# A change to a kernel

A Trainium2 kernel in Tile. Each change is traced through the code before it is run; then its result is given, and at the end why.

## The inputs

From the reference program:

~~~python
D_MODEL = 1024
BATCH = 1
SEQ = 256
DEPTH = 2
MEM_LEN = 256
MLA_HEADS = 8
MLA_NOPE = 64
MLA_ROPE = 32
MLA_V = 64
Q_LORA = 384
KV_LORA = 256
ROPE_THETA = 10000.0
Q_BLOCK = 128
HG_HEADS = 4
HG_KDIM = 128
HG_VDIM = 128
HG_CHUNK = 64
MEM_HEADS = 4
MEM_HDIM = 128
D_FF = 2816
N_BRANCH = 3
NORM_EPS = 1e-6
MLA_QK = MLA_NOPE + MLA_ROPE
HG_K = HG_HEADS * HG_KDIM
HG_V = HG_HEADS * HG_VDIM
MEM_W = MEM_HEADS * MEM_HDIM
IN_SPLITS = (Q_LORA, KV_LORA, MLA_ROPE, HG_K, HG_K, HG_V, HG_V, MEM_W, N_BRANCH * D_MODEL)
D_IN = sum(IN_SPLITS)
CHUNK = 64
MIX_WIDTH = D_MODEL
RWKV_HEADS = 8
RWKV_HEAD_DIM = 64
RWKV_WIDTH = RWKV_HEADS * RWKV_HEAD_DIM
DECAY_LORA = 64
ICL_LORA = 64
GATE_LORA = 128
RWKV_IN = 3 * RWKV_WIDTH + DECAY_LORA + ICL_LORA + GATE_LORA
RET_HEADS = 4
RET_QK_DIM = 64
RET_V_DIM = 128
RET_QK_WIDTH = RET_HEADS * RET_QK_DIM
RET_V_WIDTH = RET_HEADS * RET_V_DIM
RET_IN = 2 * RET_QK_WIDTH + 2 * RET_V_WIDTH
PROJ_WIDTH = RWKV_IN + RET_IN
LN_X_EPS = 64e-5
def setup_inputs(seed=0):
    out = dict(first_inputs(seed))
    for name, value in second_inputs(seed + 1).items():
        if name != "x":
            out[name + "_2"] = value
    return out
def setup_inputs(seed=0):
    import zlib
    import numpy as np
    out = dict(_drawn_inputs(seed))
    spreads = {}
    factors = {'q_lat_norm': 8.0,
     'kv_lat_norm': 6.675,
     'hg_out_norm': 3.937,
     'mem_norm': 8.0,
     'ffn2_norm': 2.922,
     'k_k_2': 3.215,
     'ln_x_b_2': 8.0}
    for name, (base, spread) in spreads.items():
        noise = np.random.default_rng([zlib.crc32(name.encode()), seed]).standard_normal(out[name].shape)
        drawn = base * np.exp(spread * noise) if base else spread * noise
        out[name] = __import__('jax').numpy.asarray(drawn.astype(out[name].dtype))
    for name, factor in factors.items():
        out[name] = (out[name] * factor).astype(out[name].dtype)
    return out
~~~

## The kernel

This version passes the check below. Parts that the changes do not touch are left out, as marked.

~~~python
import math
from contextlib import ExitStack
import numpy as np
import concourse.bass as bass
import concourse.tile as tile
from concourse import mybir
F32 = mybir.dt.float32
F32R = mybir.dt.float32r
I32 = mybir.dt.int32
U8 = mybir.dt.uint8
AF = mybir.ActivationFunctionType
ALU = mybir.AluOpType
AX = mybir.AxisListType
P = 128
GK = 2
RAWB = 4
HIB = 3
TMPB = {"h": 2, "si": 3, "sq": 1, "ca": 3, "cb": 2, "pt": 2}
def granules(K, cols):
    kt=K//P; out=[]
    for c0,cn in cols:
        for k0 in range(0,kt,GK):
            out.append((c0,cn,k0,min(GK,kt-k0)))
    return out
def pack(w, cols):
    K=w.shape[0]; parts=[]
    for c0,cn,k0,kn in granules(K,cols):
        b=w[k0*P:(k0+kn)*P, c0:c0+cn].reshape(kn,P,cn).transpose(1,0,2)
        parts.append(np.ascontiguousarray(b).reshape(-1))
    return np.concatenate(parts)
LV=[64,32,16,8,4,2,1]
def host_consts1():
    j=np.arange(128)[:,None]; t=np.arange(128)[None,:]
    mats=[(j>t)]
    for H in LV:
# ... lines 36 to 39 left out
    M=np.concatenate([m.astype(np.float32) for m in mats],1)
# ... lines 41 to 45 left out
    causal=np.where(j>=t,0.0,-1e30).astype(np.float32)
    invf=np.float32(10000.0)**(-np.arange(0,32,2,dtype=np.float32)/np.float32(32))
    invf=np.tile(invf.astype(np.float32)[None],(128,1))
    return np.ascontiguousarray(np.concatenate([np.eye(128,dtype=np.float32),M,masks,causal,invf],1))
W_IN_COLS=[(0,384),(384,288),(672,512),(1184,512),(1696,512),(2208,512),(2720,512)]+[(3232+i*512,512) for i in range(6)]
def host_consts2():
    j=np.arange(128)[:,None]; t=np.arange(128)[None,:]; m=63
    f=lambda x:x.astype(np.float32)
    triI=f(j<=t)-f(j<=m)*np.ones((1,128),np.float32); triE=f(j<t)-f(j<=m)*np.ones((1,128),np.float32)
    ch=np.tile(f(j>m),(1,2)); cl=np.tile(f(j<=m),(1,2))
    jj=j%64; tt=np.arange(64)[None,:]
    ic=f(jj==tt)
    lv=[f((jj//(2*mm)==tt//(2*mm))&((jj//mm)%2==0)&((tt//mm)%2==1)) for mm in (1,2,4,8,16,32)]+[f(jj<tt)]
    D=[]
    i256=np.arange(256)[None,:];
    for h in range(4):
        gam=1.0-2.0**(-5-h); d=i256-j
        same=(i256//64)==(j//64); later=(j//64)<(i256//64)
        D.append(np.where(same,gam**np.abs(d),np.where(later,gam**d.clip(0),0.0))*0.125)
    D=np.concatenate(D,1).astype(np.float32)
    f32=np.float32
    inv=(f32(1)/(f32(10000.0)**(np.arange(32,dtype=f32)*(f32(1)/f32(31))))).astype(f32)
    ang=(np.arange(256,dtype=f32)[:,None]*inv[None]).astype(f32).astype(np.float64)
    cs=np.stack([np.cos(ang),np.sin(ang)],1).astype(f32).reshape(2,128,2,32).transpose(1,0,2,3).reshape(128,128)
    fl=np.concatenate([triI,triE,ch,cl]+lv+[ic,D,cs],1).astype(f32)
    st=-(j<t).astype(np.int32); sb=-(jj<tt).astype(np.int32); inc=-(j<=t).astype(np.int32)
    return np.ascontiguousarray(fl), np.ascontiguousarray(np.concatenate([st,inc,sb],1))
W2_COLS=[(1536,256),(512,512),(0,512),(1024,512),(1792,512),(2304,512),(2816,512)]
CDEC=math.exp(-0.5)
W_IN_ORDER=[0,1,2,3,4,5,6, 7,8, 11,12, 9,10]
def pack_win(w):
    cols=[W_IN_COLS[i] for i in W_IN_ORDER]
    return pack(w,cols)
def colpack(v): return np.ascontiguousarray(v.reshape(-1,128).T)
def pack_wout2(w):
    return np.concatenate([pack(w[512:],[(0,512)]),pack(w[512:],[(512,512)]),pack(w[:512],[(0,512)]),pack(w[:512],[(512,512)])])
def rows2(inp,L):
    rr=np.concatenate([inp["k_k_2"][L],inp["k_a_2"][L],inp["r_k_2"][L].reshape(-1),inp["shift_mu_2"][L][:1536],inp["ln_x_w_2"][L],inp["ln_x_b_2"][L]])
    return np.ascontiguousarray(np.tile(rr[None],(128,1)))
def mul_cols(mu):
    o=np.zeros((128,3),np.float32); o[:64,0]=mu[1536:1600]; o[:64,1]=mu[1600:1664]; o[:,2]=mu[1664:1792]; return o
NAMES1 = ["ffn1_norm", "mix_norm", "q_lat_norm", "kv_lat_norm", "hg_out_norm", "mem_norm", "ffn2_norm"]
COLS = {}
_n = 0
for _l in range(2):
    for _k, _w in zip(NAMES1, (8, 8, 3, 2, 1, 8, 8)):
        COLS[_k, _l] = (_n, _w); _n += _w
    for _k in ("ffn1_norm_2", "mix_norm_2", "ffn2_norm_2"):
        COLS[_k, _l] = (_n, 8); _n += 8
    COLS["mul_2", _l] = (_n, 3); _n += 3
COLS["fin", 0] = (_n, 8); _n += 8
NCOL = _n
H512 = [(0, 512), (512, 512)]
UP = [(i * 512, 512) for i in range(11)]
class Krn:
    def __init__(s, tc, ctx):
        s.tc = tc; nc = s.nc = tc.nc
        e = ctx.enter_context
        s.const = e(tc.tile_pool(name="const", bufs=1))
        s.xp = e(tc.tile_pool(name="xp", bufs=1))
        s.rawp = e(tc.tile_pool(name="raw", bufs=RAWB))
        s.hip = e(tc.tile_pool(name="hi", bufs=HIB))
        s.lop = e(tc.tile_pool(name="lo", bufs=HIB))
        s.slp = e(tc.tile_pool(name="slots", bufs=1))
        s.tmp = e(tc.tile_pool(name="tmp", bufs=3))
        s.sm = e(tc.tile_pool(name="sm", bufs=3))
        s.mm = e(tc.tile_pool(name="mm", bufs=3, space=bass.MemoryType.PSUM))
        s.axp = e(tc.tile_pool(name="ax", bufs=3, space=bass.MemoryType.PSUM))
        s.bxp = e(tc.tile_pool(name="bx", bufs=2, space=bass.MemoryType.PSUM))
        s.mhalf = s.const.tile([P, 16], F32, name="mhalf")
        nc.vector.memset(s.mhalf, -0.5)
        s.x = s.const.tile([P, 2, 1024], F32, name="x")
        s.rmem = [None, None]
    def load(s, src, off, n):
        nc=s.nc
        raw=s.first if s.first is not None else s.raw(src[off:off+P*n].rearrange("(p f) -> p f",p=P))
        s.first=None
        hi=s.hip.tile([P,GK*512],F32R,tag="hi",name="hi"); lo=s.lop.tile([P,GK*512],F32R,tag="lo",name="lo")
        nc.scalar.activation(out=hi[:,:n],in_=raw,func=AF.Copy)
        nc.vector.tensor_tensor(out=lo[:,:n],in0=raw,in1=hi.bitcast(F32)[:,:n],op=ALU.subtract)
        return hi,lo
    def raw(s, src, eng=None):
        t=s.rawp.tile([P,GK*512],F32,tag="raw",name="raw"); n=src.shape[1]
        (eng or s.nc.sync).dma_start(out=t[:,:n],in_=src); return t[:,:n]
    def gemm(s, src, off, K, cols, lhs, evict):
        nc=s.nc; kt=K//P
        for ci,(c0,cn) in enumerate(cols):
            ps=[s.mm.tile([P,512],F32,tag="mm",name="mm") for t in range(2)]
            for k0 in range(0,kt,GK):
                kn=min(GK,kt-k0); n=kn*cn
                hi,lo=s.load(src,off,n); off+=P*n
                for t in range(2):
                    for k in range(kn):
                        xh,xl=lhs(k0+k,t)
                        h=hi[:,k*cn:(k+1)*cn]; l=lo[:,k*cn:(k+1)*cn]
                        st=(k0+k==0); en=(k0+k==kt-1)
                        nc.tensor.matmul(ps[t][:,:cn],lhsT=xh,rhs=h,start=st,stop=False)
                        nc.tensor.matmul(ps[t][:,:cn],lhsT=xh,rhs=l,start=False,stop=False)
                        nc.tensor.matmul(ps[t][:,:cn],lhsT=xl,rhs=h,start=False,stop=en)
            for t in range(2): evict(ci,t,ps[t])
        return off
    def new_xT(s):
        s.xh=s.xp.tile([P,8,256],F32R,tag="xh",name="xh"); s.xl=s.xp.tile([P,8,256],F32R,tag="xl",name="xl")
        s.new_r()
    def new_r(s):
        s.ss=s.sm.tile([P,2,2],F32,tag="ss",name="ss")
        s.r=[s.sm.tile([P,1],F32,tag=f"r{t}",name=f"r{t}") for t in range(2)]
    def xpart(s, n, t, gain, square=True, move=True):
        nc=s.nc
        if n==0 and t==0 and move: s.new_xT()
        xs=s.x[:,t,n*512:(n+1)*512]
        if square: s.square(n,t)
        if gain is not None and move: s.xtrans(n,t,gain)
        if square: s.rms(n,t)
    def square(s, n, t):
        nc=s.nc; xs=s.x[:,t,n*512:(n+1)*512]
        sq=s.t("sq")
        nc.scalar.activation(out=sq,in_=xs,func=AF.Square,scale=1.0/32,accum_out=s.ss[:,t,n:n+1])
    def xtrans(s, n, t, gain):
        nc=s.nc; xs=s.x[:,t,n*512:(n+1)*512]
        ps=s.bx([P,4,P])
        for k in range(4): nc.tensor.transpose(ps[:,k,:],xs[:,k*P:(k+1)*P],s.ident)
        for k in range(4):
            kk=4*n+k; g=gain[:,kk:kk+1]; oh=s.xh[:,kk,t*P:(t+1)*P]; ol=s.xl[:,kk,t*P:(t+1)*P]
            nc.scalar.activation(out=oh,in_=ps[:,k,:],func=AF.Copy,scale=g)
            nc.vector.scalar_tensor_tensor(out=ol,in0=ps[:,k,:],scalar=g,in1=oh.bitcast(F32),op0=ALU.mult,op1=ALU.subtract)
    def rms(s,n,t):
        nc=s.nc
        if n==1:
            v=s.sm.tile([P,1],F32,tag="var",name="var")
            nc.vector.tensor_scalar(v,s.ss[:,t,0:1],s.ss[:,t,1:2],1e-6,ALU.add,ALU.add)
            nc.gpsimd.tensor_tensor(out=s.r[t],in0=v,in1=s.mhalf[:,:1],op=ALU.pow)
    def resid(s, scale, gain):
        def ev(ci,t,ps):
            xs=s.x[:,t,ci*512:(ci+1)*512]
            s.nc.vector.scalar_tensor_tensor(out=xs,in0=ps,scalar=scale,in1=xs,op0=ALU.mult,op1=ALU.add)
            s.xpart(ci,t,gain)
        return ev
    def ffn(s, win, wout, gain_next, hook=None):
        nc=s.nc
        xh,xl,r=s.xh,s.xl,s.r
        hTh=[];hTl=[];sil={}
        def lhs(k,t): return xh[:,k,t*P:(t+1)*P],xl[:,k,t*P:(t+1)*P]
        def fin(t,b,si,w):
            h=s.t("h")
            nc.vector.scalar_tensor_tensor(out=h[:,:w],in0=b,scalar=r[t],in1=si,op0=ALU.mult,op1=ALU.mult)
            kn=w//P
            if t==0:
                i=len(hTh); hTh.append(s.sl(2*i,[P,4,256],F32R,"hh")); hTl.append(s.sl(2*i+1,[P,4,256],F32R,"hl"))
            ps=s.bx([P,4,P])
            for k in range(kn): nc.tensor.transpose(ps[:,k,:],h[:,k*P:(k+1)*P],s.ident)
            oh=hTh[-1][:,:kn,t*P:(t+1)*P]; ol=hTl[-1][:,:kn,t*P:(t+1)*P]
            nc.scalar.activation(out=oh,in_=ps[:,:kn,:],func=AF.Copy)
            nc.vector.tensor_tensor(out=ol,in0=ps[:,:kn,:],in1=oh.bitcast(F32),op=ALU.subtract)
        def ev(ci,t,ps):
            if ci==10:
                si=s.t("si")
                nc.scalar.activation(out=si[:,:256],in_=ps[:,:256],func=AF.Silu,scale=r[t])
                fin(t,ps[:,256:512],si[:,:256],256)
            elif ci%2==0:
                sil[t]=s.t("si")
                nc.scalar.activation(out=sil[t],in_=ps,func=AF.Silu,scale=r[t])
            else: fin(t,ps,sil[t],512)
            if hook is not None and t==1: hook(ci)
        s.gemm(win[0],win[1],1024,UP,lhs,ev)
        def lhs2(k,t): return hTh[k//4][:,k%4,t*P:(t+1)*P],hTl[k//4][:,k%4,t*P:(t+1)*P]
        s.gemm(wout[0],wout[1],2816,H512,lhs2,s.resid(0.5,gain_next))
    def sl(s,i,shape,dt=F32,name="slot"):
        return s.slp.tile(shape,dt,tag=f"s{i}",name=name)
    def ax(s,shape):
        return s.axp.tile(shape,F32,tag="ax",name="ax")
    def bx(s,shape):
        return s.bxp.tile(shape,F32,tag="bx",name="bx")
    def t(s,tag):
        return s.tmp.tile([P,512],F32,tag=tag,name=tag,bufs=TMPB[tag])
    def small(s,n,tag="sm"):
        return s.sm.tile([P,n],F32,tag=tag,name=tag)
    def rsq(s,out,ss,n,scale,eps):
        nc=s.nc
        nc.vector.tensor_scalar(out,ss,scale,eps,ALU.mult,ALU.add)
        nc.gpsimd.tensor_tensor(out=out,in0=out,in1=s.mhalf[:,:n],op=ALU.pow)
    def split(s,ps,oh,ol,gain=None):
        nc=s.nc
        if gain is None:
            nc.scalar.activation(out=oh,in_=ps,func=AF.Copy)
            nc.vector.tensor_tensor(out=ol,in0=ps,in1=oh.bitcast(F32),op=ALU.subtract)
        else:
            nc.scalar.activation(out=oh,in_=ps,func=AF.Copy,scale=gain)
            nc.vector.scalar_tensor_tensor(out=ol,in0=ps,scalar=gain,in1=oh.bitcast(F32),op0=ALU.mult,op1=ALU.subtract)
    def trans(s,ps,src):
        s.nc.tensor.transpose(ps,src,s.ident)
    def setup1b(s,consts,pos,hlb):
        nc=s.nc; c=s.const1; d=s.nc.scalar
        raw=s.raw
        st=raw(consts[:,128:1152]); s.M=c.tile([P,9*128],F32R,name="M"); nc.vector.tensor_copy(s.M[:,:1024],st)
        yield
        st=raw(consts[:,1152:2176]); nc.vector.tensor_copy(s.M[:,1024:],st[:,:128])
        s.hmask=c.tile([P,7,128],U8,name="hmask"); nc.vector.tensor_copy(s.hmask,st[:,128:].rearrange("p (a b) -> p a b",a=7))
        yield
        st=raw(consts[:,2176:2320])
        s.causal=c.tile([P,128],F32,name="causal"); nc.gpsimd.tensor_copy(s.causal,st[:,:128])
        invf=st[:,128:144]
        pi=c.tile([P,2],I32,name="posi"); d.dma_start(out=pi,in_=pos)
        pf=c.tile([P,2],F32,name="posf"); nc.vector.tensor_copy(pf,pi)
        ang=c.tile([P,2,2,16],F32,name="ang"); q=c.tile([P,2,2,16],F32,name="angq")
# ... lines 251 to 254 left out
        for k,sh in ((0,0.0),(1,0.25)):
            nc.vector.tensor_scalar(q[:,:,k],ang[:,:,k],1/(2*math.pi),sh,ALU.mult,ALU.add)
        nc.vector.tensor_scalar(q,q,12582912.0,None,ALU.add)
        nc.vector.tensor_scalar(q,q,12582912.0,None,ALU.subtract)
        for C_ in (C1,C2,C3,C4):
            nc.vector.scalar_tensor_tensor(out=ang,in0=q,scalar=-float(C_),in1=ang,op0=ALU.mult,op1=ALU.add)
        nc.vector.tensor_scalar_add(ang[:,:,1],ang[:,:,1],math.pi/2)
        nc.vector.tensor_scalar(ang,ang,-3.1415925,3.1415925,ALU.max,ALU.min)
        s.sc=c.tile([P,2,2,16],F32,name="sc")
# ... lines 264 to 271 left out
        s.lb=c.tile([P,512],F32,name="lb"); s.omlb=c.tile([P,512],F32,name="omlb")
# ... lines 273 to 276 left out
    def mixer1(s,l,W,G,memd,gain_next):
        nc=s.nc; xh,xl,r=s.xh,s.xl,s.r
        v=nc.vector; a=nc.scalar; g=nc.gpsimd; te=nc.tensor
        def lhs(k,t): return xh[:,k,t*P:(t+1)*P],xl[:,k,t*P:(t+1)*P]
        win,off=W["w_in"]
        def chunk(ci,ev):
            nonlocal off
            off=s.gemm(win,off,1024,[W_IN_COLS[ci]],lhs,lambda _,t,ps:ev(t,ps))
        nr=[s.sm.tile([P,1],F32,tag=f"nr{t}",name="nr") for t in range(2)]
        rh=[s.sm.tile([P,1],F32,tag=f"rh{t}",name="rh") for t in range(2)]
# ... lines 287 to 289 left out
        rq=[s.sm.tile([P,1],F32,tag=f"rq{t}",name="rq") for t in range(2)]
        def ev(t,ps):
            cq=s.t("h"); a.activation(out=cq[:,:384],in_=ps[:,:384],func=AF.Copy,scale=r[t])
            sq=s.t("sq"); ss=s.small(1); a.activation(out=sq[:,:384],in_=cq[:,:384],func=AF.Square,accum_out=ss)
            s.rsq(rq[t],ss,1,1/384,1e-6)
            pt=s.bx([P,4,P])
            for k in range(3): s.trans(pt[:,k],cq[:,k*P:(k+1)*P])
            for k in range(3): s.split(pt[:,k],cqh[:,k,t*P:(t+1)*P],cql[:,k,t*P:(t+1)*P],G["q_lat"][:,k:k+1])
        chunk(0,ev)
        ckv=s.sl(2,[P,2,2,256],F32R,"ckv")
        qsb=s.slp.tile([P,2,9,96],F32,tag="e0",name="qsb")
        g.memset(qsb[:,:,8,0:64],0.0)
        def ev(t,ps):
            ck=s.t("h"); a.activation(out=ck[:,:288],in_=ps[:,:288],func=AF.Copy,scale=r[t])
            sq=s.t("sq"); ss=s.small(1); a.activation(out=sq[:,:256],in_=ck[:,:256],func=AF.Square,accum_out=ss)
            rk=s.small(1,"rk"); s.rsq(rk,ss,1,1/256,1e-6)
            g.tensor_copy(qsb[:,t,8,64:96],ck[:,256:288])
            v.tensor_scalar_mul(ck[:,:256],ck[:,:256],rk)
            pt=s.bx([P,4,P])
            for k in range(2): s.trans(pt[:,k],ck[:,k*P:(k+1)*P])
            for k in range(2): s.split(pt[:,k],ckv[:,0,k,t*P:(t+1)*P],ckv[:,1,k,t*P:(t+1)*P],G["kv_lat"][:,k:k+1])
        chunk(1,ev)
        hqT=s.sl(4,[P,2,4,P],F32,"hqT"); hkT=s.sl(5,[P,2,4,P],F32,"hkT")
        def ev(t,ps):
            q=s.t("h"); a.activation(out=q,in_=ps,func=AF.Silu,scale=r[t])
            pt=s.bx([P,4,P])
            for h in range(4): s.trans(pt[:,h],q[:,h*P:(h+1)*P])
            v.tensor_copy(hqT[:,t],pt)
# ... lines 318 to 335 left out
        qT=s.slp.tile([96,8,256],F32,tag="e1",name="qT"); kT=s.slp.tile([96,8,256],F32,tag="e2",name="kT")
        def ev(ci,t,ps):
            a.activation(out=qsb[:,t,4*ci:4*ci+4,:],in_=ps[:,:384].rearrange("p (h d) -> p h d",h=4),func=AF.Copy,scale=rq[t])
            if ci==1:
                rp=qsb[:,t,:,64:96].rearrange("p h (u d) -> p h u d",u=2)
# ... lines 341 to 347 left out
                for hg in range(2):
                    pt=s.ax([P,4,P])
                    for h in range(4): s.trans(pt[:96,h],qsb[:,t,hg*4+h,:])
                    a.activation(out=qT[:,hg*4:hg*4+4,t*P:(t+1)*P],in_=pt[:96],func=AF.Copy)
                pt=s.ax([P,4,P])
                s.trans(pt[:96,0],qsb[:,t,8,:])
# ... lines 354 to 357 left out
        for p2 in range(2):
            pk=s.ax([P,2,256])
            for pp in range(2):
                p=2*p2+pp
                for k in range(2):
                    h_=hi[:,k*512+p*P:k*512+p*P+P]; l_=lo[:,k*512+p*P:k*512+p*P+P]
                    te.matmul(pk[:,pp],lhsT=h_,rhs=ckv[:,0,k],start=(k==0),stop=False)
                    te.matmul(pk[:,pp],lhsT=h_,rhs=ckv[:,1,k],start=False,stop=False)
                    te.matmul(pk[:,pp],lhsT=l_,rhs=ckv[:,0,k],start=False,stop=(k==1))
            for o in range(2):
                a.activation(out=kT[0:64,4*p2+o:4*p2+o+3:2,:],in_=pk[64*o:64*o+64],func=AF.Copy)
        vs=s.sl(8,[P,2,512],F32,"vs")
        wv,ov=W["w_uv"]
        s.gemm(wv,ov,256,[(0,512)],lambda k,t:(ckv[:,0,k,t*P:(t+1)*P],ckv[:,1,k,t*P:(t+1)*P]),lambda c,t,ps:a.activation(out=vs[:,t],in_=ps,func=AF.Copy))
        oh=s.sl(0,[P,4,256],F32R,"oh"); ol=s.sl(1,[P,4,256],F32R,"ol")
        sc=96.0**-0.5
        for t in range(2):
            po=s.ax([P,8,64])
            lsum=s.sm.tile([P,8],F32,tag="lsum",name="lsum")
            nh=4 if t==0 else 2; w=P*(t+1)
            for h0 in range(0,8,nh):
                pscore=s.ax([P,nh,w])
                for h in range(nh): te.matmul(pscore[:,h],lhsT=qT[:,h0+h,t*P:(t+1)*P],rhs=kT[:,h0+h,:w],start=True,stop=True)
                sm=s.t("ca"); smv=sm.rearrange("p (h k) -> p h k",h=nh)
                if t==1: a.activation(out=smv[:,:,:P],in_=pscore[:,:,:P],func=AF.Copy)
                v.tensor_tensor(out=smv[:,:,w-P:],in0=pscore[:,:,w-P:],in1=s.causal.rearrange("p (o k) -> p o k",o=1).to_broadcast([P,nh,P]),op=ALU.add)
                mx=s.small(4,"mx"); v.tensor_reduce(out=mx[:,:nh],in_=smv,axis=AX.X,op=ALU.max)
# ... lines 385 to 388 left out
                PT=s.t("pt"); v.tensor_copy(PT,pt.rearrange("p a b -> p (a b)"))
# ... lines 390 to 392 left out
            rl=s.sm.tile([P,8],F32,tag="rl",name="rl"); v.reciprocal(rl,lsum)
# ... lines 394 to 398 left out
        hv=s.sl(9,[P,2,512],F32,"hv"); hs=s.sl(10,[P,2,512],F32,"hs")
        chunk(4,lambda t,ps:a.activation(out=hv[:,t],in_=ps,func=AF.Copy,scale=r[t]))
        chunk(5,lambda t,ps:a.activation(out=hs[:,t],in_=ps,func=AF.Silu,scale=r[t]))
        AT=s.slp.tile([P,3,4,P],F32,tag="e2",name="AT")
# ... lines 403 to 406 left out
        for t in range(2):
# ... lines 408 to 410 left out
            for grp in range(2):
                c0=4*grp+t
                E=s.slp.tile([P,4,4,P],F32,tag=f"e{grp}",name="E")
                for h in range(4):
                    pe=s.ax([P,4,P]); pf=pe.rearrange("p a b -> p (a b)")
                    te.matmul(pf,lhsT=gh[:,t,h*P:(h+1)*P],rhs=s.M[:,c0*P:(c0+4)*P],start=True,stop=False)
                    te.matmul(pf,lhsT=gl[:,t,h*P:(h+1)*P],rhs=s.M[:,c0*P:(c0+4)*P],start=False,stop=True)
                    a.activation(out=E[:,:,h,:],in_=pe,func=AF.Exp)
                for i in range(4):
# ... lines 420 to 424 left out
                    H=LV[c-1]
# ... lines 426 to 433 left out
        for h in range(4): te.matmul(pg[:,h],lhsT=X128[:,0,h],rhs=X128[:,1,h],start=True,stop=True)
        a.activation(out=AT[:,2],in_=pg,func=AF.Copy)
        for t in range(2):
            po=s.ax([P,4,P])
            for h in range(4):
                te.matmul(po[:,h],lhsT=AT[:,t,h],rhs=hv[:,t,h*P:(h+1)*P],start=True,stop=(t==0))
                if t: te.matmul(po[:,h],lhsT=AT[:,2,h],rhs=hv[:,0,h*P:(h+1)*P],start=False,stop=True)
            sq=s.t("ca"); ss=s.small(4,"hss"); rr=s.small(4,"hrr")
            a.activation(out=sq,in_=po.rearrange("p a b -> p (a b)"),func=AF.Square)
# ... lines 443 to 450 left out
        for t in range(2):
            mt=s.raw(memd[t*P:(t+1)*P])
            if l==0:
# ... lines 454 to 457 left out
                s.rmem[t]=s.const1.tile([P,1],F32,name=f"rmem{t}"); s.rsq(s.rmem[t],ss[:,0:1],1,1/1024,1e-6)
# ... lines 459 to 463 left out
        def ev(c,t,ps):
            if c==1: a.activation(out=vm[:,t],in_=ps,func=AF.Copy,scale=s.rmem[t]); return
            k=s.t("h"); a.activation(out=k,in_=ps,func=AF.Copy,scale=s.rmem[t])
            pt=s.bx([P,4,P])
            for h in range(4): s.trans(pt[:,h],k[:,h*P:(h+1)*P])
            v.tensor_copy(kTm[:,:,t*P:(t+1)*P],pt)
        wm,om=W["w_mem_kv"]
        s.gemm(wm,om,1024,[(0,512),(512,512)],lambda k,t:(mh[0][k//4][:,k%4,t*P:(t+1)*P],mh[1][k//4][:,k%4,t*P:(t+1)*P]),ev)
        def ev(t,ps):
            q=s.t("h"); a.activation(out=q,in_=ps,func=AF.Copy,scale=r[t])
            pt=s.bx([P,4,P])
            for h in range(4): s.trans(pt[:,h],q[:,h*P:(h+1)*P])
            v.tensor_copy(mqT[:,:,t*P:(t+1)*P],pt)
# ... lines 477 to 479 left out
        for t in range(2):
            po=s.ax([P,4,P]); lsum=s.sm.tile([P,8],F32,tag="lsum",name="lsum")
            for h0 in range(0,4,2):
# ... lines 483 to 490 left out
                PT=s.t("pt"); v.tensor_copy(PT,pt.rearrange("p a b -> p (a b)"))
# ... lines 492 to 494 left out
            rl=s.sm.tile([P,8],F32,tag="rl",name="rl"); v.reciprocal(rl[:,:4],lsum[:,:4])
# ... lines 496 to 501 left out
        mT=[s.slp.tile([P,8,256],F32R,tag=f"e{i}",name="mT") for i in range(2)]
# ... lines 503 to 509 left out
            def ev(n,t,ps):
                if bi==0:
                    v.scalar_tensor_tensor(out=m[n][:,t],in0=gt[n][:,t],scalar=1.0,in1=ps,op0=ALU.add,op1=ALU.mult); return
                v.scalar_tensor_tensor(out=gt[n][:,t],in0=gt[n][:,t],scalar=1.0,in1=ps,op0=ALU.add,op1=ALU.mult)
                v.tensor_tensor(out=m[n][:,t],in0=m[n][:,t],in1=gt[n][:,t],op=ALU.add)
                if bi==2:
                    pt=s.bx([P,4,P])
                    for k in range(4): s.trans(pt[:,k],m[n][:,t,k*P:(k+1)*P])
                    s.split(pt,mT[0][:,4*n:4*n+4,t*P:(t+1)*P],mT[1][:,4*n:4*n+4,t*P:(t+1)*P])
# ... lines 519 to 521 left out
    def setup2(s,fl,msk):
        nc=s.nc; c=s.const2; d=nc.scalar
        st=s.slp.tile([P,260],F32,tag="e0",name="st"); d.dma_start(out=st,in_=fl[:,0:260])
        s.tri=c.tile([P,260],F32R,name="tri"); nc.vector.tensor_copy(s.tri,st)
        lv=s.slp.tile([P,7,64],F32,tag="e1",name="lv"); d.dma_start(out=lv,in_=fl[:,260:708].rearrange("p (a b) -> p a b",a=7))
        s.lvm=c.tile([P,7,64],U8,name="lvm"); nc.vector.tensor_copy(s.lvm,lv)
        s.ic=c.tile([P,1,64],F32,name="ic"); d.dma_start(out=s.ic[:,0],in_=fl[:,708:772])
        s.D=c.tile([P,4,256],F32,name="D"); d.dma_start(out=s.D,in_=fl[:,772:1796].rearrange("p (a b) -> p a b",a=4))
        s.rcs=c.tile([P,2,2,32],F32,name="rcs"); d.dma_start(out=s.rcs,in_=fl[:,1796:1924].rearrange("p (a b c) -> p a b c",a=2,b=2))
        s.amask=c.tile([P,1,2,P],I32,name="amask"); d.dma_start(out=s.amask,in_=msk[:,0:256].rearrange("p (o a b) -> p o a b",o=1,a=2))
        s.bmask=c.tile([P,1,64],I32,name="bmask"); d.dma_start(out=s.bmask[:,0],in_=msk[:,256:320])
    def mixer2(s,W,G,gain_next):
        nc=s.nc; xh,xl,r=s.xh,s.xl,s.r
        v=nc.vector; a=nc.scalar; g=nc.gpsimd; te=nc.tensor; d=nc.scalar
        def lhs(k,t): return xh[:,k,t*P:(t+1)*P],xl[:,k,t*P:(t+1)*P]
        win,off=W["w_in"]
        def chunk(ci,ev):
            nonlocal off
            off=s.gemm(win,off,1024,[W2_COLS[ci]],lhs,lambda _,t,ps:ev(t,ps))
        lw=s.slp.tile([P,3,512],F32,tag="e0",name="lora")
        d.dma_start(out=lw[0:65,0],in_=W["wl"]); d.dma_start(out=lw[0:65,1],in_=W["al"]); d.dma_start(out=lw[:,2],in_=W["gl"])
        rows=s.slp.tile([P,3,512],F32,tag="e1",name="rows"); d.dma_start(out=rows,in_=W["rows"][:,0:1536].rearrange("p (a b) -> p a b",a=3))
        mu=s.slp.tile([P,3,512],F32,tag="e2",name="mu"); d.dma_start(out=mu,in_=W["rows"][:,1536:3072].rearrange("p (a b) -> p a b",a=3))
        ln=s.const2.tile([P,2,512],F32,tag="ln",name="ln"); d.dma_start(out=ln,in_=W["rows"][:,3072:4096].rearrange("p (a b) -> p a b",a=2))
        lT=s.sl(16,[P,3,257],F32,"lT"); lS=s.sl(17,[P,3,256],F32,"lS")
        g.memset(lT[:,:,0:1],0.0); g.memset(lS[64:96,0:2,:],1.0)
        def ev(t,ps):
            p=s.t("h"); a.activation(out=p[:,:256],in_=ps[:,:256],func=AF.Copy,scale=r[t])
            pt=s.bx([P,4,P])
            s.trans(pt[:64,0],p[:,0:64]); s.trans(pt[:64,1],p[:,64:128]); s.trans(pt[:,2],p[:,128:256])
            c=slice(1+t*P,1+(t+1)*P)
            a.activation(out=lT[0:64,0:2,c],in_=pt[0:64,0:2],func=AF.Copy); a.activation(out=lT[:,2,c],in_=pt[:,2],func=AF.Copy)
            o=slice(t*P,(t+1)*P)
            for i,n in ((0,64),(1,64),(2,P)):
# ... lines 556 to 562 left out
        def shifted(ci,tile_,mi,ps_):
            def ev(t,ps):
                prev=ps_
                a.activation(out=tile_[:,t],in_=ps,func=AF.Copy,scale=r[t])
                if t==0: g.memset(prev[0:1,0],0.0)
                else: g.dma_start(out=prev[0:1,1],in_=tile_[127:128,0])
                g.dma_start(out=prev[1:P,t],in_=tile_[0:P-1,t])
                if t==1:
                    for u in range(2):
                        (g if mi!=1 else v).tensor_tensor(out=prev[:,u],in0=prev[:,u],in1=tile_[:,u],op=ALU.subtract)
                        v.tensor_tensor(out=prev[:,u],in0=prev[:,u],in1=mu[:,mi],op=ALU.mult)
                        v.tensor_tensor(out=tile_[:,u],in0=tile_[:,u],in1=prev[:,u],op=ALU.add)
# ... lines 575 to 595 left out
        bon=s.sm.tile([P,2,8],F32,tag="bon",name="bon")
        h8=lambda x:x.rearrange("p (h d) -> p h d",h=8)
        bc8=lambda x:x.rearrange("p (h o) -> p h o",o=1).to_broadcast([P,8,64])
        for t in range(2):
# ... lines 600 to 602 left out
            ss=s.small(8,"kss"); v.tensor_reduce(out=ss,in_=h8(sq),axis=AX.X,op=ALU.add)
            v.tensor_scalar_max(ss,ss,1e-24); g.tensor_tensor(out=ss,in0=ss,in1=s.mhalf[:,:8],op=ALU.pow)
            v.tensor_tensor(out=h8(kkt),in0=h8(kkt),in1=bc8(ss),op=ALU.mult)
            v.scalar_tensor_tensor(out=kht,in0=at[:,t],scalar=-1.0,in1=rows[:,1],op0=ALU.add,op1=ALU.mult)
            v.scalar_tensor_tensor(out=kht,in0=kht,scalar=1.0,in1=kt,op0=ALU.add,op1=ALU.mult)
            pI=s.ax([P,512]); pE=s.ax([P,512])
            for (pp,c) in ((pI,0),(pE,128)):
                te.matmul(pp,lhsT=s.tri[:,c:c+P],rhs=sgh[:,t],start=True,stop=False)
                te.matmul(pp,lhsT=s.tri[:,c:c+P],rhs=sgl[:,t],start=False,stop=True)
            Em=s.t("si"); a.activation(out=Em,in_=pI,func=AF.Exp,scale=CDEC)
            Ep=s.t("si"); a.activation(out=Ep,in_=pI,func=AF.Exp,scale=-CDEC)
# ... lines 614 to 621 left out
            for src,dst in ((bt,bkT[t][:,0]),(kt_,bkT[t][:,1]),(Ex,arT[t][:,:,0]),(Ep,arT[t][:,:,1])):
                pt=s.ax([P,4,P])
                for p in range(4): s.trans(pt[:,p],src[:,p*P:(p+1)*P])
                a.activation(out=dst,in_=pt,func=AF.Copy)
            rk=s.t("h"); g.tensor_tensor(out=rk,in0=rtile[:,t],in1=kht,op=ALU.mult)
            g.tensor_tensor(out=rk,in0=rk,in1=rows[:,2],op=ALU.mult)
            v.tensor_reduce(out=bon[:,t],in_=h8(rk),axis=AX.X,op=ALU.add)
        shifted(3,vt,2,s.sl(3,[P,2,512],F32,"prev"))
        mixT=[s.slp.tile([P,8,256],F32R,tag=f"e{i}",name="mixT") for i in range(2)]
        Gs=[[s.sl(i,[P,4,2,P],F32,"G") for i in ids] for ids in ((16,17,3,4),(0,1,9,10))]
        XG=[s.sl(6+t,[P,2,8,64],F32,"XG") for t in range(2)]
        def unit(t,h,c): return Gs[t][2*(c//2)+h%2][:,h//2,c%2]
# ... lines 634 to 637 left out
        def grams(t):
            C=XG[t][:,0]; Go=XG[t][:,1]
            for c in range(2):
                for p0 in (0,2):
                    for o in range(2):
# ... lines 643 to 647 left out
                        else:
                            for b in blk: v.tensor_tensor(out=q3(C[b,h0:h0+3:2]),in0=q3(pg[b,:,0,b]),in1=s.bmask[b].to_broadcast([64,2,64]),op=ALU.bitwise_and)
                            a.activation(out=Go[b0,h0:h0+3:2],in_=pg[b0,:,0,b1],func=AF.Copy)
                            v.tensor_tensor(out=q3(Gs[t][o][:,p0:p0+2,1]),in0=q3(pg[:,:,1]),in1=s.amask[:,:,1].to_broadcast([P,2,P]),op=ALU.bitwise_and)
        def inv_steps(t):
            C=XG[t][:,0]; Go=XG[t][:,1]
            B=s.sl(14+t,[P,8,P],F32,"B")
            g.memset(B[b0,:,b1],0.0); g.memset(B[b1,:,b0],0.0)
            src=C
            for lv in range(7):
                M=s.t("pt").rearrange("p (a b) -> p a b",a=8)
# ... lines 659 to 664 left out
                for u in range(2):
                    for b in blk: a.activation(out=B[b,u::2,b],in_=pt[blk[u],:,b],func=AF.Copy)
                yield
                if lv==6: break
# ... lines 669 to 676 left out
            W=s.t("ca").rearrange("p (a b) -> p a b",a=8)
# ... lines 678 to 682 left out
        def interleave(gens):
            gens=list(gens)
            while gens:
                gens=[x for x in gens if next(x,1) is None]
        S0=s.sl(5,[P,4,P],F32,"S0"); g.memset(S0,0.0)
        def outputs(t):
            pr=s.ax([P,8,64])
            for h in range(8):
                if t and h%2==0: te.matmul(pr[:,h:h+2],lhsT=arT[t][:,h//2,0],rhs=S0[:,h//2],start=True,stop=False)
                te.matmul(pr[:,h],lhsT=unit(t,h,2),rhs=vt[:,t,h*64:(h+1)*64],start=(t==0),stop=(t==0 or h%2==1))
            R=s.t("ca"); v.tensor_copy(R,pr.rearrange("p a b -> p (a b)"))
            pu=s.ax([P,8,64])
            for h in range(8): te.matmul(pu[:,h],lhsT=unit(t,h,0),rhs=R[:,h*64:(h+1)*64],start=True,stop=True)
            U=s.t("ca"); v.tensor_copy(U,pu.rearrange("p a b -> p (a b)"))
            if t==0:
                pS=s.ax([P,4,P])
                for p in range(4):
                    te.matmul(pS[:,p],lhsT=bk0[:,0,p*P:(p+1)*P],rhs=U[:,p*P:(p+1)*P],start=True,stop=False)
                    te.matmul(pS[:,p],lhsT=bk0[:,1,p*P:(p+1)*P],rhs=vt[:,0,p*P:(p+1)*P],start=False,stop=True)
                for o in (0,64):
                    v.tensor_tensor(out=S0[o:o+64,:,o:o+64],in0=pS[o:o+64,:,o:o+64],in1=fac[o:o+64].rearrange("p (a b) -> p a b",b=2)[:,:,0:1].to_broadcast([64,4,64]),op=ALU.mult)
            py=s.ax([P,8,64])
            for h in range(8):
                if t and h%2==0: te.matmul(py[:,h:h+2],lhsT=arT[t][:,h//2,1],rhs=S0[:,h//2],start=True,stop=False)
                te.matmul(py[:,h],lhsT=unit(t,h,3),rhs=vt[:,t,h*64:(h+1)*64],start=(t==0),stop=False)
                te.matmul(py[:,h],lhsT=unit(t,h,1),rhs=U[:,h*64:(h+1)*64],start=False,stop=(t==0 or h%2==1))
            mean=s.small(8,"mean"); v.tensor_reduce(out=mean,in_=py,axis=AX.X,op=ALU.add)
            v.tensor_scalar_mul(mean,mean,1/64)
# ... lines 711 to 723 left out
        rqk=s.sl(18,[P,4,256],F32,"rqk"); rvg=s.slp.tile([P,2,2,512],F32,tag="e2",name="rvg")
        def ev_qk(t,ps):
            x=s.t("h"); a.activation(out=x,in_=ps,func=AF.Copy,scale=r[t])
            m=s.t("si"); n=s.t("si")
            x4,m4,n4=[z.rearrange("p (h u d) -> p h u d",h=8,u=2) for z in (x,m,n)]
            bc=lambda i:s.rcs[:,t,i].rearrange("p (a d) -> p a d",a=1).to_broadcast([P,16,32])
            x3,m3,n3=[z.rearrange("p (h d) -> p h d",h=16) for z in (x,m,n)]
            v.tensor_tensor(out=m3,in0=x3,in1=bc(0),op=ALU.mult); g.tensor_tensor(out=n3,in0=x3,in1=bc(1),op=ALU.mult)
            v.tensor_tensor(out=x4[:,:,0],in0=m4[:,:,0],in1=n4[:,:,1],op=ALU.subtract)
            v.tensor_tensor(out=x4[:,:,1],in0=n4[:,:,0],in1=m4[:,:,1],op=ALU.add)
            pt=s.bx([P,4,P])
            for k in range(4): s.trans(pt[:,k],x[:,k*P:(k+1)*P])
            a.activation(out=rqk[:,:,t*P:(t+1)*P],in_=pt,func=AF.Copy)
        def ret_chunks(which):
            if 4 in which: chunk(4,ev_qk)
            if 5 in which: chunk(5,lambda t,ps:a.activation(out=rvg[:,0,t],in_=ps,func=AF.Copy,scale=r[t]))
            if 6 in which: chunk(6,lambda t,ps:a.activation(out=rvg[:,1,t],in_=ps,func=AF.Silu,scale=r[t]))
        def ret_core():
            RA=s.xp.tile([P,4,384],F32,tag="xl",name="RA")
            for h in range(4):
                pb=64*(h%2); pr=h//2
                pa=s.bx([P,512])
                te.matmul(pa[:,0:256],lhsT=rqk[pb:pb+64,2+pr,0:P],rhs=rqk[pb:pb+64,pr,:],start=True,stop=True)
                te.matmul(pa[:,256:384],lhsT=rqk[pb:pb+64,2+pr,P:256],rhs=rqk[pb:pb+64,pr,P:256],start=True,stop=True)
                v.tensor_tensor(out=RA[:,h,0:256],in0=pa[:,0:256],in1=s.D[:,h],op=ALU.mult)
                v.tensor_tensor(out=RA[:,h,256:384],in0=pa[:,256:384],in1=s.D[:,h,0:128],op=ALU.mult)
            for t in range(2):
                po=s.bx([P,4,P])
                for h in range(4):
                    te.matmul(po[:,h],lhsT=RA[:,h,t*P:(t+1)*P],rhs=rvg[:,0,0,h*P:(h+1)*P],start=True,stop=(t==0))
                    if t: te.matmul(po[:,h],lhsT=RA[:,h,256:384],rhs=rvg[:,0,1,h*P:(h+1)*P],start=False,stop=True)
                sq=s.t("si"); ss=s.small(4,"hss"); rr=s.small(4,"hrr")
                a.activation(out=sq,in_=po.rearrange("p a b -> p (a b)"),func=AF.Square)
                v.tensor_reduce(out=ss,in_=sq.rearrange("p (a b) -> p a b",a=4),axis=AX.X,op=ALU.add)
                s.rsq(rr,ss,4,1/128,1e-6)
                y=s.t("si")
                for h in range(4): v.scalar_tensor_tensor(out=y[:,h*P:(h+1)*P],in0=po[:,h],scalar=rr[:,h:h+1],in1=rvg[:,1,t,h*P:(h+1)*P],op0=ALU.mult,op1=ALU.mult)
                pt=s.bx([P,4,P])
                for k in range(4): s.trans(pt[:,k],y[:,k*P:(k+1)*P])
                s.split(pt,mixT[0][:,4:8,t*P:(t+1)*P],mixT[1][:,4:8,t*P:(t+1)*P])
        ret_chunks((4,5)); grams(0); grams(1)
        interleave(inv_steps(t) for t in range(2))
        outputs(0); ret_chunks((6,)); ret_core(); outputs(1)
        wt,ot=W["w_out"]
        ps=[[s.mm.tile([P,512],F32,tag="mm",name="mm") if n+t<2 else s.bx([P,512]) for t in range(2)] for n in range(2)]
        ev=s.resid(1.0,gain_next)
        for half in (1,0):
            for n in range(2):
                for k0 in range(0,4,GK):
                    hi,lo=s.load(wt,ot,GK*512); ot+=P*GK*512
                    for t in range(2):
                        for k in range(GK):
                            xk=[m_[:,4*half+k0+k,t*P:(t+1)*P] for m_ in mixT]; h_=hi[:,k*512:(k+1)*512]; l_=lo[:,k*512:(k+1)*512]
                            st=(half==1 and k0+k==0); en=(half==0 and k0+k==3)
                            te.matmul(ps[n][t],lhsT=xk[0],rhs=h_,start=st,stop=False)
                            te.matmul(ps[n][t],lhsT=xk[0],rhs=l_,start=False,stop=False)
                            te.matmul(ps[n][t],lhsT=xk[1],rhs=h_,start=False,stop=en)
                if half==0:
                    for t in range(2): ev(n,t,ps[n][t])
    def renorm(s, row):
        nc = s.nc
        g = s.raw(row).rearrange("p (a b) -> p a b", a=2)
        r1 = s.r; s.new_r()
        for t in range(2):
            for n in range(2):
                xs = s.x[:, t, n * 512:(n + 1) * 512]
                nc.vector.scalar_tensor_tensor(out=xs, in0=xs, scalar=r1[t], in1=g[:, n], op0=ALU.mult, op1=ALU.mult)
                nc.scalar.activation(out=s.t("sq"), in_=xs, func=AF.Square, scale=1.0 / 32, accum_out=s.ss[:, t, n:n + 1])
                s.rms(n, t)
            nc.vector.tensor_tensor(out=s.r[t], in0=s.r[t], in1=r1[t], op=ALU.mult)
    def final(s, row, store):
        nc = s.nc
        g = s.raw(row).rearrange("p (a b) -> p a b", a=2)
        for t in range(2):
            for n in range(2):
                xs = s.x[:, t, n * 512:(n + 1) * 512]
                if n == 0:
                    nc.gpsimd.tensor_tensor(out=xs, in0=xs, in1=g[:, n], op=ALU.mult)
                    nc.scalar.activation(out=xs, in_=xs, func=AF.Copy, scale=s.r[t])
                else: nc.vector.scalar_tensor_tensor(out=xs, in0=xs, scalar=s.r[t], in1=g[:, n], op0=ALU.mult, op1=ALU.mult)
                (nc.sync if n == 0 else nc.scalar).dma_start(out=store[t * P:(t + 1) * P, n * 512:(n + 1) * 512], in_=xs)
def blocks(tc, A, out):
    nc = tc.nc
    with ExitStack() as ctx:
        s = Krn(tc, ctx)
        s.ident = s.const.tile([P, P], F32, name="ident"); nc.scalar.dma_start(out=s.ident, in_=A["consts1"][:, 0:128])
        s.first = s.raw(A["ffn1_up"][0:P * GK * 512].rearrange("(p f) -> p f", p=P), nc.scalar)
        for n in range(2):
            for t in range(2):
                nc.sync.dma_start(out=s.x[:, t, n * 512:(n + 1) * 512], in_=A["x"][t * P:(t + 1) * P, n * 512:(n + 1) * 512])
                if n + t == 0: s.cols = s.const.tile([P, NCOL], F32, name="cols"); nc.scalar.dma_start(out=s.cols, in_=A["cols"])
        col = lambda k, l: s.cols[:, COLS[k, l][0]:COLS[k, l][0] + COLS[k, l][1]]
        lay = lambda k, l: (A[k], l * (A[k].shape[0] // 2))
        with tc.tile_pool(name="const1", bufs=1) as s.const1:
            setup = s.setup1b(A["consts1"], A["pos"], A["hlb"])
            def hook(ci):
                if ci % 2 == 0: next(setup, None)
            for n in range(2):
                for t in range(2): s.xpart(n, t, col("ffn1_norm", 0), square=False)
            for n in range(2):
                for t in range(2): s.xpart(n, t, None, move=False)
            for l in range(2):
                s.ffn(lay("ffn1_up", l), lay("ffn1_down", l), col("mix_norm", l), hook if l == 0 else None)
                W = {k: lay(k, l) for k in ("w_in", "w_uq", "w_uk", "w_uv", "w_mem_kv", "w_o", "w_out")}
                G = {"q_lat": col("q_lat_norm", l), "kv_lat": col("kv_lat_norm", l), "hg_out": col("hg_out_norm", l), "mem": col("mem_norm", l)}
                s.mixer1(l, W, G, A["mem"], col("ffn2_norm", l))
                if l == 1:
                    s.gb = s.const.tile([P, 8], F32, name="gb"); nc.vector.tensor_tensor(out=s.gb, in0=s.cols[:, COLS["fin", 0][0]:COLS["fin", 0][0] + 8], in1=col("ffn1_norm_2", 0), op=ALU.mult)
                s.ffn(lay("ffn2_up", l), lay("ffn2_down", l), col("ffn1_norm", 1) if l == 0 else s.gb)
        with tc.tile_pool(name="const2", bufs=1) as s.const2:
            s.renorm(A["final_rows"][:, 0:1024])
            s.setup2(A["consts2"], A["masks2"])
            for l in range(2):
                s.ffn(lay("ffn1_up_2", l), lay("ffn1_down_2", l), col("mix_norm_2", l))
                W = {"w_in": lay("w_in_2", l), "w_out": lay("w_out_2", l), "wl": A["wl"][l], "al": A["al"][l], "gl": A["gl"][l], "rows": A["rows"][l]}
                s.mixer2(W, {"mul": col("mul_2", l)}, col("ffn2_norm_2", l))
                s.ffn(lay("ffn2_up_2", l), lay("ffn2_down_2", l), col("ffn1_norm_2", 1) if l == 0 else None)
            s.final(A["final_rows"][:, 1024:2048], out)
def layout(inp):
    D_FF = 2816
    both = lambda f: np.concatenate([f(0), f(1)])
    def up(gate, upw):
        parts = [x for i in range(5) for x in (gate[:, i * 512:(i + 1) * 512], upw[:, i * 512:(i + 1) * 512])] + [gate[:, 2560:], upw[:, 2560:]]
        return pack(np.concatenate(parts, 1), UP)
    A = {}
    A["x"] = inp["x"][0]; A["mem"] = inp["mem"][0]
    A["pos"] = np.ascontiguousarray(inp["positions"].reshape(2, 128).T)
    A["hlb"] = np.ascontiguousarray(np.tile(inp["hg_lower_bounds"][None], (128, 1, 1)))
    A["consts1"] = host_consts1()
    A["consts2"], A["masks2"] = host_consts2()
    cols = np.zeros((P, NCOL), np.float32)
    for (k, l), (o, w) in COLS.items():
        cols[:, o:o + w] = mul_cols(inp["shift_mu_2"][l]) if k == "mul_2" else colpack(inp["final_norm"] if k == "fin" else inp[k][l])
    A["cols"] = cols
    A["final_rows"] = np.ascontiguousarray(np.tile(np.concatenate([inp["final_norm"], inp["final_norm_2"]])[None], (P, 1)))
    for f in ("ffn1", "ffn2"):
        A[f + "_up"] = both(lambda l: up(inp[f"w_{f}_in"][l][:, :D_FF], inp[f"w_{f}_in"][l][:, D_FF:]))
        A[f + "_down"] = both(lambda l: pack(inp[f"w_{f}_out"][l], H512))
        A[f + "_up_2"] = both(lambda l: up(inp[f"{f}_w_gate_2"][l], inp[f"{f}_w_up_2"][l]))
        A[f + "_down_2"] = both(lambda l: pack(inp[f"{f}_w_down_2"][l], H512))
    A["w_in"] = both(lambda l: pack_win(inp["w_in"][l]))
    A["w_uq"] = both(lambda l: pack(inp["w_uq"][l], [(0, 384), (384, 384)]))
    for k in ("w_uk", "w_uv"): A[k] = both(lambda l: pack(inp[k][l], [(0, 512)]))
    A["w_mem_kv"] = both(lambda l: pack(inp["w_mem_kv"][l], H512))
    A["w_o"] = both(lambda l: np.concatenate([pack(inp[n][l], H512) for n in ("w_o_mla", "w_o_mem", "w_o_hg")]))
    A["w_out"] = both(lambda l: pack(inp["w_out"][l], H512))
    A["w_in_2"] = both(lambda l: pack(inp["w_in_2"][l], W2_COLS))
    A["w_out_2"] = both(lambda l: pack_wout2(inp["w_out_2"][l]))
    A["wl"] = np.concatenate([inp["w_lora_up_2"], inp["w0_2"][:, None]], 1)
    A["al"] = np.concatenate([inp["a_lora_up_2"], inp["a0_2"][:, None]], 1)
    A["gl"] = inp["g_lora_up_2"]
    A["rows"] = np.stack([rows2(inp, l) for l in range(2)])
    return {k: np.ascontiguousarray(v) for k, v in A.items()}
def kernel(**inputs):
    import concourse.bacc as bacc
    from concourse.bass_utils import run_bass_kernel_spmd
    A = layout({k: np.asarray(v) for k, v in inputs.items()})
    nc = bacc.Bacc("TRN2", target_bir_lowering=False, num_devices=1)
    arrays, aps = {}, {}
    for k, a in A.items():
        name = f"in_{k}_dram"
        arrays[name] = a
        aps[k] = nc.dram_tensor(name, a.shape, mybir.dt.from_np(a.dtype), kind="ExternalInput").ap()
    out = nc.dram_tensor("out_0_dram", (1, 256, 1024), F32, kind="ExternalOutput").ap()
    with tile.TileContext(nc) as tc:
        blocks(tc, aps, out[0])
    r = run_bass_kernel_spmd(nc, [arrays], core_ids=[0])
    return r.results[0]["out_0_dram"]
~~~

## The check

Each version is built for the chip and then run in the instruction-level simulator with its race detector on. The run must end, and the outputs must be finite and agree with the reference within bounds. A version can fail by a data race, a semaphore race, a deadlock, NaN or inf, wrong values, a read of memory that it has not written, or a refusal by the build. The simulator fills memory that was never written with NaN and refuses most reads of bytes that still belong to an earlier tile. Tile gives a tile its slot at its first write; tiles of one tag take their slots in the order in which the code first writes them, while other ready work may be reordered; a deadlock over slots is found when the kernel is built.

## Change 1, to the kernel above

~~~diff
--- before.py
+++ after.py
@@ -123,6 +123,8 @@
         hi=s.hip.tile([P,GK*512],F32R,tag="hi",name="hi"); lo=s.lop.tile([P,GK*512],F32R,tag="lo",name="lo")
         nc.scalar.activation(out=hi[:,:n],in_=raw,func=AF.Copy)
         nc.vector.tensor_tensor(out=lo[:,:n],in0=raw,in1=hi.bitcast(F32)[:,:n],op=ALU.subtract)
+        if s.after:
+            s.after.pop(0)()
         return hi,lo
     def raw(s, src, eng=None):
         t=s.rawp.tile([P,GK*512],F32,tag="raw",name="raw"); n=src.shape[1]
@@ -807,11 +809,12 @@
     with ExitStack() as ctx:
         s = Krn(tc, ctx)
         s.ident = s.const.tile([P, P], F32, name="ident"); nc.scalar.dma_start(out=s.ident, in_=A["consts1"][:, 0:128])
+        s.cols = s.const.tile([P, NCOL], F32, name="cols"); nc.scalar.dma_start(out=s.cols, in_=A["cols"])
         s.first = s.raw(A["ffn1_up"][0:P * GK * 512].rearrange("(p f) -> p f", p=P), nc.scalar)
+        nc.scalar.activation(out=s.const.tile([P, 16], F32, name="warm"), in_=s.mhalf, func=AF.Copy)
         for n in range(2):
             for t in range(2):
                 nc.sync.dma_start(out=s.x[:, t, n * 512:(n + 1) * 512], in_=A["x"][t * P:(t + 1) * P, n * 512:(n + 1) * 512])
-                if n + t == 0: s.cols = s.const.tile([P, NCOL], F32, name="cols"); nc.scalar.dma_start(out=s.cols, in_=A["cols"])
         col = lambda k, l: s.cols[:, COLS[k, l][0]:COLS[k, l][0] + COLS[k, l][1]]
         lay = lambda k, l: (A[k], l * (A[k].shape[0] // 2))
         with tc.tile_pool(name="const1", bufs=1) as s.const1:
@@ -820,8 +823,7 @@
                 if ci % 2 == 0: next(setup, None)
             for n in range(2):
                 for t in range(2): s.xpart(n, t, col("ffn1_norm", 0), square=False)
-            for n in range(2):
-                for t in range(2): s.xpart(n, t, None, move=False)
+            s.after = [lambda n=n, t=t: s.xpart(n, t, None, move=False) for n in range(2) for t in range(2)]
             for l in range(2):
                 s.ffn(lay("ffn1_up", l), lay("ffn1_down", l), col("mix_norm", l), hook if l == 0 else None)
                 W = {k: lay(k, l) for k in ("w_in", "w_uq", "w_uk", "w_uv", "w_mem_kv", "w_o", "w_out")}
~~~

### Trace

1. The hunks, in order:
   - `load` gains `if s.after: s.after.pop(0)()` after the `hi`/`lo` writes. It touches pools `hi`, `lo`, and through the thunk `sq`, `var`, `ss`, `r0`, `r1`.
   - `blocks` moves the `cols` tile and its DMA ahead of `s.first`; shape [128, NCOL], const pool.
   - A new const tile `warm`, [128,16] F32, is written by ScalarE from `s.mhalf`.
   - The old `cols` line inside the x loop goes.
   - The four `xpart(n,t,None,move=False)` calls become four lambdas in `s.after`.

2. Does `s.after` exist at the first `load`? `Krn.__init__` does not set it. Calls before the assignment are `s.raw(...)` and `s.xpart(..., square=False)`. The latter runs `new_xT` and `xtrans`, and neither calls `load`. `setup1b` is a generator and does not run until `hook`. The list is assigned before `for l in range(2)`, so the first `load`, inside `s.ffn`, finds it.

3. Which values do the lambdas carry? `lambda n=n, t=t` binds at creation, in the order (0,0),(0,1),(1,0),(1,1). The closure reads `s.x`, `s.ss` and `s.r` when it is called. With `move=False`, `new_xT` is skipped. With gain None, `xtrans` is skipped. What remains is `square(n,t)`, then `rms(n,t)`, which acts only for n==1.

4. Loads of the first gemm: K=1024, kt=8, GK=2, so k0=0,2,4,6, four loads for ci=0.
   - Load 1 (k0=0, raw is `s.first`): pops (0,0), writes ss[:,0,0].
   - Load 2: writes ss[:,1,0].
   - Load 3: writes ss[:,0,1], then `var`, then r[0] on GpSimd.
   - Load 4: writes ss[:,1,1], then r[1].
   - Load 5 (ci=1, k0=0): the list is empty, hence false, and stays so to the end.

5. Is r read before it is written? The first reader is `ev` for ci=0: `nc.scalar.activation(out=sil[t],...,scale=r[t])`. It is issued by `for t in range(2): evict(ci,t,ps[t])`, after the k0 loop and so after load 4. Four loads match four thunks exactly. `ffn` takes `r=s.r` before the writes, but that is the same list of tiles that `rms` writes through `s.r[t]`; no `new_r` comes between, since the next is in `resid` at the down projection. The read follows the write in code order, and Tile tracks it.

6. Is x still the original when squared? x is next written by `resid`'s `scalar_tensor_tensor`, after all eleven up chunks. The four squares come earlier. The DMA writes of x precede all of them in code, and every quarter is covered: n*512 for n=0,1 and t=0,1.

7. Can the later squares make a slot cycle? `sq` has one buffer and nothing reads what `square` writes there; each Square waits only for the previous one to finish. `hi`/`lo` of load i are written before the thunk and read by matmuls that wait for nothing the thunk produces. `mm` tiles are evicted after r, and r depends on x, `ss`, `var` and `mhalf` only. On ScalarE the order is hi copy, Square, hi copy; no Square needs a later hi copy. The cycle does not form.

8. Hook interplay: `hook(ci)` first fires after evict of ci=0, t=1, when all thunks are spent. `setup1b` takes `raw` slots as before. Its left-out lines are unaffected by names changed here.

9. `cols` move: its DMA now precedes the first readers even more clearly, `gain[:,kk:kk+1]` in `xtrans`. `s.ident` is untouched. `NCOL` is 2*(38+24+3)+8=138, so the slices are unchanged.

10. `warm`: the input is `s.mhalf`, written whole by `nc.vector.memset(s.mhalf, -0.5)`, 16 columns. Both operands are SBUF F32, and Copy with SBUF in and out is legal on ScalarE. Nobody reads it, just as the `sq` that `square` writes is never read. The name is unique in the const pool, so no one-buffer tag is shared with a live tile.

11. Space, per partition: const 9352; xp 16384; raw 16384; hi+lo 24576; s0 to s18 at 4096 give at most 77824; e0 to e2 24576; tmp 13*2048=26624; const2 11728. The sum is 207448 against about 208 KiB, leaving about 5,400. `sm`, about 25 tags of three buffers at 32 bytes, adds near 2400. `warm` adds 64 bytes. About 3000 remain. The const1 phase shows about 11000 bytes, with some lines left out in `setup1b`, so that total cannot be closed exactly from the print; 64 bytes is a small growth.

12. Weighing: no fault was met. The riskiest new access is the ci=0 read of r[1], written by the fourth thunk; `for t in range(2): evict(ci,t,ps[t])` standing after the four-load loop closes it. The values computed are the same as before, only issued later. The forecast is that the version passes.

Verdict before the run: it passes the check (chance of passing: 95 in 100).

### Result

The version passed the check.

## Why change 1 passed

A near version read memory that it had not written, or went out of bounds:

~~~text
RuntimeError: Attempt to read data for sbuf tensor r1_108 (id: 15) accessed memory that's uninitialized
~~~

From that version to this one:

~~~diff
--- before.py
+++ after.py
@@ -125,6 +125,5 @@
         nc.vector.tensor_tensor(out=lo[:,:n],in0=raw,in1=hi.bitcast(F32)[:,:n],op=ALU.subtract)
         if s.after:
-            f=s.after.pop(0)
-            if f is not None: f()
+            s.after.pop(0)()
         return hi,lo
     def raw(s, src, eng=None):
@@ -813,4 +812,5 @@
         s.cols = s.const.tile([P, NCOL], F32, name="cols"); nc.scalar.dma_start(out=s.cols, in_=A["cols"])
         s.first = s.raw(A["ffn1_up"][0:P * GK * 512].rearrange("(p f) -> p f", p=P), nc.scalar)
+        nc.scalar.activation(out=s.const.tile([P, 16], F32, name="warm"), in_=s.mhalf, func=AF.Copy)
         for n in range(2):
             for t in range(2):
@@ -824,5 +824,5 @@
             for n in range(2):
                 for t in range(2): s.xpart(n, t, col("ffn1_norm", 0), square=False)
-            s.after = [None] + [lambda n=n, t=t: s.xpart(n, t, None, move=False) for n in range(2) for t in range(2)]
+            s.after = [lambda n=n, t=t: s.xpart(n, t, None, move=False) for n in range(2) for t in range(2)]
             for l in range(2):
                 s.ffn(lay("ffn1_up", l), lay("ffn1_down", l), col("mix_norm", l), hook if l == 0 else None)
~~~

The version holds because the norm scales are written in code order before their first reader. `gemm` with K=1024 and `GK = 2` makes four `load` calls (k0 = 0, 2, 4, 6) before `for t in range(2): evict(ci,t,ps[t])`. With `s.after = [lambda ...]` holding exactly four thunks in the order (0,0), (0,1), (1,0), (1,1), load 3 writes `s.r[0]` and load 4 writes `s.r[1]`. The eviction of ci=0 then reads both as `scale=r[t]`.

The near version put `[None]` in front, five entries for four loads. Loads 1 to 4 popped None, (0,0), (0,1) and (1,0), so `r[0]` was written and `r[1]` was not. The thunk (1,1) was left for load 5, at ci=1, after the Silu of t=1 had been issued. The message names `r1_108` as uninitialized, which is that tile, and no complaint names r0.

The rule comes from the code and the message: Tile follows dependencies in the order in which the code issues accesses, and a write issued after a read cannot feed it. `s.after.pop(0)()` runs one thunk per load with no empty trip. The `warm` activation reads only `s.mhalf`, writes a tile that nothing reads, and has no part in this.

On a chip. No chip run of this version is shown, and a pass in the simulator leaves that open.

The trace in hindsight. Steps 4 and 5 decided it: four thunks against four loads before the first eviction, with `r[1]` written by the fourth. The near version's message confirms that this count has no slack.

Step 7 says "each Square waits only for the previous one to finish"; each Square also reads `xs`, so it waits for the DMA of its quarter of `s.x` as well. The conclusion on the cycle stands, since that DMA depends on no thunk.

Recounted and right: NCOL 138, the sum 207448, the margin about 5,400. Step 11 rested on an estimate for `sm` and on left-out `setup1b` lines; the pass settles that doubt about space, and the step 7 doubt about a slot deadlock.

To carry over. When work is deferred into a queue popped once per load, count the pops that happen before the first reader of each deferred result, placeholders included, and check that the thunk writing the last result falls within them.
